# A change to a kernel

A Trainium2 kernel in raw Bass. Each change is traced through the code before it is run; then its result is given, and at the end why.

## The inputs

From the reference program:

~~~python
D_MODEL = 1024
BATCH = 1
SEQ = 128
DEPTH = 2
DEC_BATCH = 1
DEC_SEQ = 256
PAST_LEN = 128
GRID_W = 64
D_CONV = 512
CONV_WIDTH = 31
N_HEADS_B = 4
HEAD_DIM_B = 64
D_ATTN = N_HEADS_B * 2 * HEAD_DIM_B
D_IN_EVEN = 2 * D_CONV + 3 * D_ATTN
D_MIX_OUT = D_CONV + D_ATTN
N_FOURIER_GROUPS = 4
N_EXPERT_GROUPS = 4
EXPERTS_PER_GROUP = 4
N_EXPERTS = N_EXPERT_GROUPS * EXPERTS_PER_GROUP
TOP_K_IN_GROUP = 2
D_EXPERT = 512
ROPE_BASE = 10000.0
Q_BLOCK = 128
N_ATTN_LAYERS = (DEPTH + 1) // 2
N_FOURIER_LAYERS = DEPTH // 2
EPS = 1e-6
kernel_name = 'hybrid_diffusion_conv_diffattn_fnet_hmoe_step'
~~~

The reference program's inputs, by name, type and shape:

~~~text
x_prompt: float32 [1, 128, 1024]
x_sample: float32 [1, 256, 1024]
cache_k: float32 [1, 1, 128, 4, 128]
cache_v: float32 [1, 1, 128, 4, 128]
c: float32 [1, 1024]
c_ctx: float32 [1024]
w_mod: float32 [2, 1024, 6144]
b_mod: float32 [2, 6144]
norm1_g: float32 [2, 1024]
norm2_g: float32 [2, 1024]
w_in_even: float32 [1, 1024, 2560]
conv_w: float32 [1, 31, 512]
conv_b: float32 [1, 512]
conv_ln_g: float32 [1, 512]
conv_ln_b: float32 [1, 512]
lambda_q1: float32 [1, 64]
lambda_k1: float32 [1, 64]
lambda_q2: float32 [1, 64]
lambda_k2: float32 [1, 64]
subln_g: float32 [1, 128]
w_out_even: float32 [1, 1024, 1024]
w_fnet: float32 [1, 1024, 1024]
w_router_group: float32 [2, 1024, 4]
b_router_group: float32 [2, 4]
w_router_expert: float32 [2, 1024, 16]
b_router_expert: float32 [2, 16]
w_gate_exp: float32 [2, 16, 1024, 512]
w_up_exp: float32 [2, 16, 1024, 512]
w_down_exp: float32 [2, 16, 512, 1024]
final_norm_g: float32 [1024]
~~~

## The kernel

This version passes the check below. Parts that the changes do not touch are left out, as marked.

~~~python
import numpy as np
import concourse.bass as bass
from concourse import mybir
from contextlib import ExitStack
D = 1024
TOK = 384
TB = 3
NE = 16
SLOTS = 2 * TOK
# ... lines 10 to 15 stand in the diff
ZL = ZS + 256 + PAD
CL = ZL - 2 * PAD
# ... lines 18 to 23 stand in the diff
def ring(g):
    return g + sum(n for n, a in zip(PLAIN_N, (WOUT, MOE0, WF)) if g >= a)
def plain_ring(q):
    part = sum(q >= q0 for q0 in PLAIN_0) - 1
    return PLAIN_AT[part] + q - PLAIN_0[part]
C_ID, C_TRI, C_ONE = 0, 128, 256
# ... lines 30 to 35 left out
C_N = 619
# ... lines 37 to 73 left out
def build(nc, x_prompt, x_sample, cache_k, cache_v, c, c_ctx, w_mod, b_mod, norm1_g, norm2_g, w_in_even,
# ... lines 75 to 78 left out
    f32, f32r, i32 = mybir.dt.float32, mybir.dt.float32r, mybir.dt.int32
    ACT, ALU, AX = mybir.ActivationFunctionType, mybir.AluOpType, mybir.AxisListType
    ds = bass.ds
    ctx = ExitStack()
    with ctx:
        def sem(name):
            return ctx.enter_context(nc.semaphore(name))
        at = [16512]
        def place(name, words, dt=f32, shape=None, over=None):
            off = over if over is not None else at[0]
            if over is None:
                at[0] += -(-4 * words // 32) * 32
            return nc.alloc_sbuf_tensor_at(name, [128] + list(shape or [words]), dt, offset=off)
        raw = place("raw", RAW * UNIT, f32, [RAW, UNIT])
        H = place("H", SPL * UNIT, f32r, [SPL, UNIT])
        L = place("L", SPL * UNIT, f32r, [SPL, UNIT])
        y = place("y", 3 * D, f32, [3, D])
        o_h = at[0]
        h = place("h", 3 * D, f32, [3, D])
        o_th, o_tl = at[0], at[0] + 12 * D
        hTh = place("hTh", 3 * D, f32r, [8, TOK])
        hTl = place("hTl", 3 * D, f32r, [8, TOK])
# ... lines 101 to 106 left out
        o_par = at[0]
# ... lines 108 to 112 left out
        wov = place("wov", 2 * UNIT, f32, [2, UNIT], over=o_par)
        o_s = at[0]
# ... lines 115 to 117 left out
        sig = place("sig", 768, f32, [2, TOK])
        end_s = at[0]
        rtmp = place("rtmp", 2048, f32, [4, 512], over=o_par)
# ... lines 121 to 126 stand in the diff
        lgT = place("lgT", TOK, over=o_s + 4096)
        ga = place("ga", 1024, over=o_s + 12288)
        gb = place("gb", 1024, over=o_s + 16384)
        pairs = [(ga, gb), (xg, yrow), (place("ga2", 1024, over=o_th), place("gb2", 1024, over=o_th + 4096))]
        xTo = place("xTo", 1024, f32, [8, 128], over=o_s + 12288)
        hTo = place("hTo", 512, f32, [4, 128], over=o_s + 16384)
        P = place("P", 3072, f32, [2, 2, 768], over=o_s)
        dftt = place("dftt", 2304, over=o_s + 12288)
        mrow_p = [place("mrow_r", 256 * PLAIN_N[1], over=o_s + 12288), place("mrow_c", 256 * PLAIN_N[2], over=o_tl)]
        assert o_s + 12288 + 9216 <= end_s
        cst = place("cst", C_N)
# ... lines 138 to 157 left out
        small = place("small", 160)
        rt = place("rt", 720)
# ... lines 160 to 166 stand in the diff
        ident = cst[:, C_ID:C_ID + 128]
        modd = nc.dram_tensor("modd", [4, 2, 3, D], f32).ap()
        modx = nc.dram_tensor("modx", [3, 2, 3 * D], f32).ap()
        xs = nc.dram_tensor("xs", [SLOTS, D], f32).ap()
        ysl = nc.dram_tensor("ysl", [SLOTS, D], f32).ap()
        s_raw = [sem(f"raw_loaded{i}") for i in range(RAW)]
        s_hi, s_lo, s_unit = sem("unit_rounded"), sem("unit_split"), sem("unit_used")
        s_cst, s_small, s_yin, s_cT = sem("consts_in"), sem("small_in"), sem("y_in"), sem("cond_in")
# ... lines 175 to 180 left out
        s_sq, s_rstd, s_h = sem("sq_sum"), sem("rstd"), sem("h_ready")
# ... lines 182 to 186 left out
        s_atp, s_aT, s_sc, s_nm, s_p = sem("qk_transposed"), sem("qk_T"), sem("scores"), sem("neg_max"), sem("probs")
        s_w, s_wtp, s_wT, s_pv, s_o = sem("weights"), sem("w_transposed"), sem("w_T"), sem("pv"), sem("o_out")
        s_lam, s_le, s_rso, s_on = sem("lam_dots"), sem("lam_exp"), sem("o_rstd"), sem("o_normed")
        s_tap = sem("taps_added")
        s_conv, s_ztp, s_zv, s_rsz, s_zn, s_zs = (sem("conv_done"), sem("z_transposed"), sem("z_var"), sem("z_rstd"),
                                                 sem("z_normed"), sem("z_silu"))
        s_yo, s_y = sem("proj_added"), sem("y_ready")
        s_wrin, s_wrh, s_wrl, s_lg = sem("router_in"), sem("router_hi"), sem("router_lo"), sem("logits")
# ... lines 195 to 202 stand in the diff
        s_ga, s_gu = [sem(f"pair_gathered{t}") for t in range(TB)], sem("pair_used")
        s_dft, s_s1, s_Pa, s_Pd, s_s2 = sem("dft_in"), sem("dft_stage1"), sem("P_act"), sem("P_dve"), sem("dft_stage2")
        s_fh, s_fl = sem("f_hi"), sem("f_lo")
        s_out, s_hold = sem("out_stored"), sem("pool_held")
        s_dch, s_pch, s_ach = sem("dve_chain"), sem("pool_chain"), sem("act_chain")
        OV = [{n: sem(f"ov{l}_{n}") for n in ("g", "i", "u", "tp", "xt", "sg", "hid", "htp", "ht", "y", "st")}
              for l in range(2)]
# ... lines 210 to 215 stand in the diff
        @block.sync
        def _(sp):
            def freed(r):
                for n, a, q0 in zip(PLAIN_N, PLAIN_AT, PLAIN_0):
                    if a <= r < a + n:
                        return s_plain, q0 + r - a + 1
                return s_lo, r - sum(n for n, a in zip(PLAIN_N, PLAIN_AT) if a < r) + 1
# ... lines 223 to 229 stand in the diff
                return w_mod[l].rearrange("(p k) n -> p k n", p=128)[:, :, col]
            def overflow_loads(l):
                O = OV[l]
# ... lines 233 to 238 stand in the diff
                                n0 = 6 * NE * (b - 1)
                                if u == 0:
                                    sp.wait_ge(O["i"], e + (17 * (b - 1) + 1))
                                if u >= 2:
                                    sp.wait_ge(O["u"], e * 6 + (n0 + u - 1))
                                sp.dma_start(wov[:, u % 2, :], expert_src(l, e, u)).then_inc(O["w"][u % 2], 16)
# ... lines 245 to 251 left out
            def mod_loads(q0, q1):
                for q in range(q0, q1):
                    m = q // 12 + 1
                    c0 = 3 * D * (m % 2) + 256 * (q % 12)
                    load(plain_ring(q), mod_src(m // 2, slice(c0, c0 + 256)), k=8)
            mod_loads(0, 18)
            wout = w_out_even[0].rearrange("(p k) n -> p k n", p=128)
            for j in range(4):
# ... lines 260 to 270 stand in the diff
                if l == 0:
                    mod_loads(33, 36)
                    wfn = w_fnet[0].rearrange("(k p) n -> p k n", p=128)
                    for j in range(4):
                        load(ring(WF + j), wfn[:, :, 256 * j:256 * j + 256], k=8)
        def hold(pool, signal, value):
            pool.wait_ge(signal, value)
            pool.sem_inc(s_hold, 1)
        def overflow_pool(pool, l):
            O = OV[l]
            pool.wait_ge(s_mx, l + 1)
            cnt = pool.value_load(mxi[0:1, 0:1], min_val=0, max_val=TOK)
            with pool.If(cnt > 128):
                for b in (1, 2):
                    with pool.Fori(0, NE) as e:
                        n0 = NE * (b - 1)
                        hold(pool, O["i"], e + (17 * (b - 1) + 1))
                        pool.indirect_dma_start(
                            out=xg[:], out_offset=None, in_=xs,
                            in_offset=bass.IndirectOffsetOnAxis(ap=gix[:, 0:1], axis=0),
                            bounds_check=SLOTS - 1, oob_is_err=False).then_inc(O["g"], 16)
# ... lines 292 to 297 left out
        def _(pool):
# ... lines 299 to 326 left out
            def finish(m):
                l, s = divmod(m, 2)
                if m > 1:
                    pool.wait_ge(s_mdone, 16 * (m - 1))
                gain = (norm1_g, norm2_g)[s][l].rearrange("(x n) -> x n", n=128)
                bias = b_mod[l, 3 * D * s:3 * D * (s + 1)].rearrange("(x n) -> x n", n=128)
                link(nc.gpsimd.memset(mgain[0:48, :], 1.0))
                for i in range(2):
                    if m < 3:
                        pool.wait_ge(s_mxs[i], 96 if m == 1 else 144)
                    else:
                        pool.wait_ge(s_mx3[i], 16)
                if m == 2:
                    pool.wait_ge(s_mx2, 16)
                pool.dma_start(mset[0:48, :], modx[m - 1].rearrange("c (x n) -> (c x) n", n=128)).then_inc(s_mset, 16)
                for cond in range(2):
                    pool.dma_start(mbias[24 * cond:24 * cond + 24, :], bias).then_inc(s_mset, 16)
                    pool.dma_start(mgain[24 * cond + 8:24 * cond + 16, :], gain).then_inc(s_mset, 16)
                pool.wait_ge(s_mset, 80 * m)
                link(nc.gpsimd.tensor_tensor(mset[0:48, :], mset[0:48, :], mbias[0:48, :], ALU.add))
                link(nc.gpsimd.tensor_scalar(mset[0:48, :], mset[0:48, :], cst[0:48, C_SC:C_SC + 1], None, ALU.add))
                link(nc.gpsimd.tensor_tensor(mset[0:48, :], mset[0:48, :], mgain[0:48, :], ALU.mult))
                pool.dma_start(modd[m].rearrange("c k (x n) -> (c k x) n", n=128), mset[0:48, :]).then_inc(s_mdone, 16)
# ... lines 350 to 356 left out
            for l in range(2):
# ... lines 358 to 396 left out
                root(small[:, 3:6], small[:, 0:3], small[:, 6:9], 1.0 / D, 3, s_rstd)
                nc.gpsimd.memset(xg[:], 0.0).then_inc(s_zp, 1)
                pool.wait_ge(s_route, l + 1)
                for t in range(TB):
                    for k in range(2):
# ... lines 402 to 431 stand in the diff
                    for k, dst in enumerate(pairs[t]):
                        pool.indirect_dma_start(
# ... lines 434 to 439 stand in the diff
                else:
                    pool.dma_start(par[:, 0, 0, :], final_norm_g.partition_broadcast(128)).then_inc(s_par, 16)
# ... lines 442 to 451 left out
        def _(pe):
            def mm(out, a, b, start, stop):
                return nc.tensor.matmul(out, a, b, start=start, stop=stop)
            def mm3(out, ah, al, bh, bl, first, last):
                mm(out, ah, bh, first, False)
                mm(out, al, bh, False, False)
                return mm(out, ah, bl, False, last)
            def wait_unit(g, i=None):
                pe.wait_ge(s_lo, g + 1 if i is None else i * 6 + (g + 1))
            def unit(g, k):
                return (H[:, g % SPL, :].rearrange("p (k n) -> p k n", k=k),
                        L[:, g % SPL, :].rearrange("p (k n) -> p k n", k=k))
            def mod():
                with pe.Fori(0, 2) as i:
                    for u in range(6):
                        wait_unit(MOD0 + u, i)
                        wh, wl = unit(MOD0 + u, 8)
# ... lines 469 to 507 left out
            for l in range(2):
# ... lines 509 to 649 left out
                tri, one = cst[:, C_TRI:C_TRI + 128], cst[:, C_ONE:C_ONE + 128]
# ... lines 651 to 653 left out
                last.then_inc(s_cum, 1)
                if l == 0:
# ... lines 656 to 696 stand in the diff
                with pe.If(cnt > 128):
                    for b in (1, 2):
                        with pe.Fori(0, NE) as e:
                            n0 = NE * (b - 1)
                            pe.wait_ge(O["g"], e * 16 + 16 * (n0 + 1))
                            v = xg[:].rearrange("p (c k) -> p k c", k=8)
# ... lines 703 to 706 left out
                            for u in range(6):
# ... lines 708 to 715 left out
                                if u < 4:
                                    w = wov[:, u % 2, :].rearrange("p (k n) -> p k n", k=4)
                                    for k in range(4):
                                        kk = 4 * (u % 2) + k
                                        last = mm(ps[:, 2 + u // 2, :], xTo[:, kk, :], w[:, k, :], kk == 0, kk == 7)
                                else:
                                    w = wov[:, u % 2, :].rearrange("p (k n) -> p k n", k=2)
                                    for k in range(2):
                                        kk = 2 * (u - 4) + k
# ... lines 725 to 730 left out
        def overflow_act(act, l):
            O = OV[l]
            act.wait_ge(s_mx, l + 1)
            cnt = act.value_load(mxi[0:1, 0:1], min_val=0, max_val=TOK)
            with act.If(cnt > 128):
                for b in (1, 2):
                    with act.Fori(0, NE) as e:
# ... lines 738 to 745 left out
                        act.wait_ge(O["htp"], e + (n0 + 1))
                        nc.scalar.activation(hTo[:], ps[:, 4, :].rearrange("p (k n) -> p k n", k=4), ACT.Copy).then_inc(O["ht"], 1)
                        act.wait_ge(O["u"], e * 6 + (6 * n0 + 6))
                        for o in range(2):
                            nc.scalar.activation(yrow[:, 512 * o:512 * o + 512], ps[:, 5 + o, :], ACT.Copy).then_inc(O["y"], 1)
        @block.scalar
        def _(act):
# ... lines 753 to 759 stand in the diff
                for t in range(TB):
                    if added is not None:
# ... lines 762 to 764 left out
                    nc.scalar.activation(h[:, t, :], y[:, t, :], ACT.Square, accum_out=small[:, t:t + 1]).then_inc(s_sq, 1)
# ... lines 766 to 799 left out
            def keep_rows(q, part, banks):
                act.wait_ge(s_plain, q + 1)
                c0 = 256 * (q - PLAIN_0[part])
                nc.scalar.activation(mrow_p[part - 1][0:2, c0:c0 + 256], ps[0:2, banks[q % 2], 0:256], ACT.Copy).then_inc(s_pev, 1)
            def store_rows(q0, q1, part, stored):
                act.wait_ge(s_pev, q1)
                c0 = 256 * (q0 - PLAIN_0[part])
                act.dma_start(modx[q0 // 12, :, 256 * (q0 % 12):256 * (q0 % 12 + q1 - q0)],
                              mrow_p[part - 1][0:2, c0:c0 + 256 * (q1 - q0)]).then_inc(stored, 16)
            for l in range(2):
                if l == 0:
                    act.wait_ge(s_yin, 16 * 13)
                    act.wait_ge(s_mrow, 1)
                    squares()
# ... lines 814 to 824 left out
                    for j in range(6):
                        act.wait_ge(s_unit, WIN + 4 + j + 1)
                        if j < 4:
                            dst = h[:, :, 256 * j:256 * j + 256]
                        else:
                            dst = vt[:, :, 256 * (j - 4):256 * (j - 4) + 256]
# ... lines 831 to 849 left out
                    for u in range(12):
# ... lines 851 to 861 left out
                        dst = cat[:, t, 512 + 128 * hd:640 + 128 * hd]
# ... lines 863 to 873 left out
                else:
# ... lines 875 to 879 left out
                    for j in range(SPL):
                        split(WF + j)
                    for q in range(4):
                        act.wait_ge(s_s1, q + 1)
                        for jj in range(2):
                            nc.scalar.activation(
                                P[:, q % 2, jj, :].rearrange("p (s n) -> p s n", s=2)[:, :, 128:384],
                                ps[:, 2 * jj + 1, :].rearrange("p (s n) -> p s n", s=2), ACT.Copy).then_inc(s_Pa, 1)
                        if q:
                            f_hi(q - 1)
                    f_hi(3)
                    for j in range(4):
                        split(WF + j + SPL)
                act.wait_ge(s_y, 2 * l + 1)
                act.wait_ge(s_kv, 32)
                squares()
                if l == 0:
                    for q in range(*SEG[0]):
                        keep_rows(q, 1, PLAIN_BANKS[1])
                act.wait_ge(s_wrin, 32 * (l + 1))
                nc.scalar.activation(wrh[:], wr[:], ACT.Copy).then_inc(s_wrh, 1)
                t_hi(2 + l)
                act.wait_ge(s_lgT, l + 1)
                nc.scalar.activation(lgT[0:20, :], ps[0:20, 6, 0:TOK], ACT.Copy).then_inc(s_lgc, 1)
# ... lines 904 to 907 left out
                if l == 0:
                    for q in range(SEG[1][0], SEG[2][1]):
# ... lines 910 to 947 stand in the diff
                        keep_rows(q, 2, PLAIN_BANKS[1])
            squares(3)
            for t in range(TB):
                act.wait_ge(s_h, 12 + t + 1)
                dst = y_prompt[0] if t == 0 else y_sample[0, 128 * (t - 1):128 * t, :]
                act.dma_start(dst, h[:, t, :]).then_inc(s_out, 16)
# ... lines 954 to 1034 left out
        def _(dve):
            n = [0]
            def link(ins):
                n[0] += 1
                ins.then_inc(s_dch, 1)
                dve.wait_ge(s_dch, n[0])
            def rest(g, i=None):
                dve.wait_ge(s_hi, g + 1 if i is None else i * 6 + (g + 1))
                nc.vector.tensor_tensor(L[:, g % SPL, :], raw[:, ring(g) % RAW, :], H[:, g % SPL, :].bitcast(f32),
                                        ALU.subtract).then_inc(s_lo, 1)
            def t_lo(r):
                for j in range(6):
                    dve.wait_ge(s_th, 6 * r + j + 1)
                    t, b = divmod(j, 2)
                    hs = (slice(None), slice(4 * b, 4 * b + 4), slice(128 * t, 128 * t + 128))
                    nc.vector.tensor_tensor(hTl[hs], ps[:, j, :].rearrange("p (k n) -> p k n", k=4),
                                            hTh[hs].bitcast(f32), ALU.subtract).then_inc(s_tl, 1)
            def mod():
                dve.wait_ge(s_bmod, 16)
                for u in range(12):
                    dve.wait_ge(s_unit, MOD0 + u + 1)
                    col = slice(256 * u, 256 * u + 256)
# ... lines 1057 to 1073 left out
            def project(g0):
                dve.wait_ge(s_gate, 16 if g0 == WOUT else 48)
                for j in range(4):
                    dve.wait_ge(s_unit, g0 + j + 1)
                    c0 = slice(256 * j, 256 * j + 256)
                    for t in range(TB):
                        ins = nc.vector.tensor_tensor(tmp3[:, t, :], ps[:, 4 * (j % 2) + t, 0:256], par[:, 2, min(t, 1), c0], ALU.mult)
                        if t < 2:
                            ins.then_inc(s_dch, 1)
                            n[0] += 1
                        else:
                            ins.then_inc(s_yo, 1)
                    dve.wait_ge(s_dch, n[0])
                    dve.wait_ge(s_yo, (0 if g0 == WOUT else 4) + j + 1)
                    link(nc.vector.tensor_tensor(y[:, :, c0], y[:, :, c0], tmp3[:], ALU.add))
                    if j == 3:
                        nc.vector.memset(rt[:, 719:720], 0.0).then_inc(s_y, 1)
                    if g0 == WF or j == 0:
                        rest(g0 + j + SPL)
            dve.wait_ge(s_sil, 2)
            nc.vector.tensor_tensor(cL[:], cS[:], cH[:].bitcast(f32), ALU.subtract).then_inc(s_cs, 1)
            for g in range(SPL):
                rest(g)
            for l in range(2):
                if l == 0:
                    mod()
                    dve.wait_ge(s_yin, 16 * 13)
                    for i in range(2):
                        last = nc.vector.scalar_tensor_tensor(out=rt[:, 64 * i:64 * i + 64], in0=lamv[:, 2 * i, :], scalar=1.0,
# ... lines 1103 to 1125 left out
                    def taps(t0, t1):
                        for tap in range(t0, t1):
                            if tap:
                                dve.wait_ge(s_tap, 4 * tap)
                            for cc in range(4):
                                src = zpad[:, cc, tap:tap + CL]
                                if tap == 0:
                                    ins = nc.vector.tensor_scalar(conv[:, cc, :], src, cw[:, cc, 0:1], cw[:, cc, 31:32],
# ... lines 1134 to 1169 left out
                    for u in range(12):
                        t, hd = divmod(u, 4)
                        x = cat[:, t, 512 + 128 * hd:640 + 128 * hd]
                        last = nc.vector.scalar_tensor_tensor(out=x, in0=x, scalar=small[:, 24 + u:25 + u], in1=sub[:],
# ... lines 1174 to 1189 left out
                else:
# ... lines 1191 to 1194 left out
                    for q in range(4):
# ... lines 1196 to 1200 left out
                        for f in ([q - 1] if q else []) + ([3] if q == 3 else []):
                            for oc in range(2):
                                dve.wait_ge(s_fh, 2 * f + oc + 1)
                                nc.vector.tensor_tensor(hTl[:, 2 * f + oc, :], ps[:, 4 + 2 * (f % 2) + oc, 0:TOK],
                                                        hTh[:, 2 * f + oc, :].bitcast(f32), ALU.subtract).then_inc(s_fl, 1)
                    project(WF)
                norm(2 * l + 1)
                dve.wait_ge(s_wrh, l + 1)
# ... lines 1209 to 1257 stand in the diff
                        with dve.Fori(0, NE) as e:
# ... lines 1259 to 1265 stand in the diff
                    ga, gb = pairs[t]
                    link(nc.vector.tensor_scalar(ga[:], ga[:], rt[:, 306 + t:307 + t], None, ALU.mult))
# ... lines 1268 to 1304 left out
~~~

## The check

Each version is built for the chip and then run in the instruction-level simulator with its race detector on. The run must end, and the outputs must be finite and agree with the reference within bounds. A version can fail by a data race, a semaphore race, a deadlock, NaN or inf, wrong values, a read of memory that it has not written, or a refusal by the build. The simulator fills memory that was never written with NaN and refuses most reads of bytes that still belong to an earlier tile. The race detector takes semaphore waits and drains, with what follows from them, as order. Queue order serves between TensorE's matmuls and transposes, except in the row-tile case below; on another engine it does not order a compute instruction's write after an earlier compute instruction's read, whatever the distance. It also counts as data races, when nothing orders them, two engines on one PSUM bank and 32-partition quadrant, reads included; two matmuls from different row tiles of one tiling mode into one bank and quadrant; and two Pool instructions in which different Q7 cores both read or both write the same 16 partitions, the cores being counted from each operand's start partition. A wait on an engine's compute instruction covers its earlier compute instructions. Most reads of SBUF or PSUM bytes last written under another tensor's name are refused, padding included.

## Change 1, to the kernel above

~~~diff
--- before.py
+++ after.py
@@ -10,6 +10,7 @@
 F = 512
 UNIT = 2048
 RAW, SPL = 6, 3
+SPLM = 4
 PAD = 15
 TAPS = 31
 ZS = 2 * PAD + 128
@@ -18,6 +19,8 @@
 EPS = 1e-6
 BIG = 100000.0
 MOD0, WIN, WOUT, MOE0, WF, MOE1, END = 0, 12, 22, 26, 122, 126, 222
+def first_of(e):
+    return 6 * e - 2 if e else 0
 PLAIN_N = (18, 9, 9)
 PLAIN_AT = (WOUT, MOE0 + PLAIN_N[0], WF + PLAIN_N[0] + PLAIN_N[1])
 PLAIN_0 = (0, PLAIN_N[0], PLAIN_N[0] + PLAIN_N[1])
@@ -121,6 +124,9 @@
         tmp3 = place("tmp3", 768, f32, [3, 256], over=o_s)
         gn = place("gn", D, over=o_h)
         xg = place("xg", 1024, over=o_s)
+        xg1 = place("xg1", 1024, over=o_h)
+        Hx = place("Hx", UNIT, f32r, over=o_par)
+        Lx = place("Lx", UNIT, f32r, over=o_par + 4 * UNIT)
         sg = place("sg", 512, over=o_s + 4096)
         hid = place("hid", 512, over=o_s + 6144)
         yrow = place("yrow", 1024, over=o_s + 8192)
@@ -160,7 +166,6 @@
         di = place("di", 8, i32)
         gtab = place("gtab", 52, i32)
         gix = place("gix", 8, i32)
-        six = place("six", 8, i32)
         mxi = place("mxi", 8, i32)
         assert at[0] <= 229344, at[0]
         ps = ctx.enter_context(nc.psum_tensor("ps", [128, 8, 512], f32))
@@ -195,8 +200,8 @@
         s_lgT, s_lgc = sem("logits_T"), sem("logits_T_copied")
         s_mx = sem("largest_count")
         s_rg, s_re, s_sel, s_cum, s_route = sem("gate_in"), sem("gate_exp"), sem("selected"), sem("counted"), sem("routed")
-        s_xsc, s_gi, s_xg, s_xtp, s_xth, s_xtl = (sem("x_scattered"), sem("idx_ready"), sem("x_gathered"),
-                                                 sem("x_transposed"), sem("x_hi"), sem("x_lo"))
+        s_xsc, s_xtp, s_xth, s_xtl = sem("x_scattered"), sem("x_transposed"), sem("x_hi"), sem("x_lo")
+        s_xg = [sem(f"x_gathered{i}") for i in range(2)]
         s_sg, s_hid, s_htp, s_hth, s_htl = sem("silu_gate"), sem("hidden"), sem("hid_transposed"), sem("hid_hi"), sem("hid_lo")
         s_yev, s_ysc = sem("y_evac"), sem("y_scattered")
         s_rd, s_re2 = sem("top2_diff"), sem("top2_exp")
@@ -210,6 +215,9 @@
         for l in range(2):
             OV[l]["w"] = [sem(f"ov{l}_w{i}") for i in range(2)]
         wexp = [t.rearrange("l e (p k) n -> l e p (k n)", p=128) for t in (w_gate_exp, w_up_exp, w_down_exp)]
+        def hi_lo(n, k):
+            a, b = (H[:, n % SPLM, :], L[:, n % SPLM, :]) if n % SPLM < SPL else (Hx[:], Lx[:])
+            return a.rearrange("p (k n) -> p k n", k=k), b.rearrange("p (k n) -> p k n", k=k)
         def expert_src(l, e, u):
             return wexp[u // 2][l, ds(e, 1), :, (u % 2) * UNIT:(u % 2 + 1) * UNIT].rearrange("a p n -> p (a n)")
         block = ctx.enter_context(nc.Block())
@@ -223,7 +231,7 @@
             def load(r, src, k=None, i=None):
                 if r >= RAW:
                     done, n = freed(r - RAW)
-                    sp.wait_ge(done, n if i is None else i * 6 + n)
+                    sp.wait_ge(done, n if i is None else i * 12 + n)
                 dst = raw[:, r % RAW, :]
                 sp.dma_start(dst.rearrange("p (k n) -> p k n", k=k) if k else dst, src).then_inc(s_raw[r % RAW], 16)
             def mod_src(l, col):
@@ -233,6 +241,7 @@
                 sp.wait_ge(s_mx, l + 1)
                 cnt = sp.value_load(mxi[0:1, 0:1], min_val=0, max_val=TOK)
                 with sp.If(cnt > 128):
+                    sp.wait_ge(s_unit, (MOE0, MOE1)[l] + 6 * NE)
                     for b in (1, 2):
                         with sp.Fori(0, NE) as e:
                             for u in range(6):
@@ -260,11 +269,20 @@
                 load(ring(WOUT + j), wout[:, :, 256 * j:256 * j + 256], k=8)
             mod_loads(18, 27)
             for l, base in enumerate((MOE0, MOE1)):
-                for u in range(6):
-                    load(ring(base + u), expert_src(l, 0, u))
-                with sp.Fori(0, NE - 1) as e:
-                    for u in range(6):
-                        load(ring(base + 6 + u), expert_src(l, e + 1, u), i=e)
+                def loads_of(e, at, i=None):
+                    for j in range(4):
+                        load(ring(base + first_of(at) + j), expert_src(l, e, j), i=i)
+                    for j in range(2 if at else 0):
+                        load(ring(base + first_of(at) + 4 + j), expert_src(l, e - 1, 4 + j), i=i)
+                loads_of(0, 0)
+                loads_of(1, 1)
+                with sp.Fori(0, 6) as i:
+                    loads_of(2 * i + 2, 2, i)
+                    loads_of(2 * i + 3, 3, i)
+                loads_of(14, 14)
+                loads_of(15, 15)
+                for j in range(2):
+                    load(ring(base + 94 + j), expert_src(l, 15, 4 + j))
                 if l == 0:
                     mod_loads(27, 33)
                 overflow_loads(l)
@@ -402,30 +420,31 @@
                         pool.indirect_dma_start(
                             out=xs, out_offset=bass.IndirectOffsetOnAxis(ap=di[:, 3 * k + t:3 * k + t + 1], axis=0),
                             in_=h[:, t, :], in_offset=None, bounds_check=SLOTS - 1, oob_is_err=False).then_inc(s_xsc, 16)
-                if l == 0:
-                    pool.dma_start(yrow[:, 0:8], consts[:, 0:8]).then_inc(s_ysc, 16)
-                def gather(k):
-                    hold(pool, s_gi, k + 1)
+                def gather(e):
                     pool.indirect_dma_start(
-                        out=xg[:], out_offset=None, in_=xs,
-                        in_offset=bass.IndirectOffsetOnAxis(ap=gix[:, 0:1], axis=0),
-                        bounds_check=SLOTS - 1, oob_is_err=False).then_inc(s_xg, 16)
+                        out=(xg, xg1)[e % 2][:], out_offset=None, in_=xs,
+                        in_offset=bass.IndirectOffsetOnAxis(ap=gtab[:, e:e + 1], axis=0),
+                        bounds_check=SLOTS - 1, oob_is_err=False).then_inc(s_xg[e % 2], 16)
+                def scatter(e):
+                    pool.wait_ge(s_yev, 2 * (NE * l + e + 1))
+                    pool.indirect_dma_start(
+                        out=ysl, out_offset=bass.IndirectOffsetOnAxis(ap=gtab[:, e:e + 1], axis=0),
+                        in_=yrow[:], in_offset=None, bounds_check=SLOTS - 1, oob_is_err=False).then_inc(s_ysc, 16)
                 pool.wait_ge(s_zp, l + 2)
+                pool.wait_ge(s_mx, l + 1)
                 pool.wait_ge(s_xsc, 96 * (l + 1))
-                gather(18 * l)
-                def rows_of(e, between=None):
-                    gather(e + (18 * l + 1))
-                    if between is not None:
-                        finish(between)
-                    hold(pool, s_yev, e * 2 + (32 * l + 2))
-                    pool.indirect_dma_start(
-                        out=ysl, out_offset=bass.IndirectOffsetOnAxis(ap=six[:, 0:1], axis=0),
-                        in_=yrow[:], in_offset=None, bounds_check=SLOTS - 1, oob_is_err=False).then_inc(s_ysc, 16)
-                with pool.Fori(0, NE - 1) as e:
-                    rows_of(e)
-                rows_of(NE - 1, between=2 if l == 0 else None)
-                pool.wait_ge(s_xg, 16 * 17 * (l + 1))
-                pool.wait_ge(s_ysc, 16 * (16 * (l + 1) + 1))
+                gather(0)
+                gather(1)
+                for e in range(NE):
+                    if e + 2 < NE:
+                        pool.wait_ge(s_xtp, NE * l + e + 1)
+                        gather(e + 2)
+                    if e == NE - 2 and l == 0:
+                        finish(2)
+                    if e:
+                        scatter(e - 1)
+                scatter(NE - 1)
+                pool.wait_ge(s_ysc, 256 * (l + 1))
                 overflow_pool(pool, l)
                 pool.wait_ge(s_mx3[0], 16)
                 for t in range(TB):
@@ -434,6 +453,7 @@
                             out=dst[:], out_offset=None, in_=ysl,
                             in_offset=bass.IndirectOffsetOnAxis(ap=di[:, 3 * k + t:3 * k + t + 1], axis=0),
                             bounds_check=SLOTS - 1, oob_is_err=False).then_inc(s_ga[t], 16)
+                pool.wait_ge(s_unit, (MOE0, MOE1)[l] + 6 * NE)
                 if l == 0:
                     pool.wait_ge(s_mdone, 32)
                     load_par(2)
@@ -656,41 +676,73 @@
                     for q in range(*SEG[2]):
                         plain(q, PLAIN_BANKS[2])
                     pe.wait_ge(s_pev, SEG[2][1])
-                def x_transposes():
-                    v = xg[:].rearrange("p (c k) -> p k c", k=8)
+                base = MOE0 if l == 0 else MOE1
+                def count(n, i, by):
+                    return n if i is None else i * (2 * by) + n
+                def x_transposes(e, i=None):
+                    pe.wait_ge(s_xg[e % 2], count(16 * (NE // 2 * l + e // 2 + 1), i, 8))
+                    v = (xg, xg1)[e % 2][:].rearrange("p (c k) -> p k c", k=8)
                     for k in range(8):
                         last = nc.tensor.transpose(ps[:, k // 4, 128 * (k % 4):128 * (k % 4) + 128], v[:, k, :], ident)
                     last.then_inc(s_xtp, 1)
-                base = MOE0 if l == 0 else MOE1
-                pe.wait_ge(s_xg, 16 * (17 * l + 1))
-                x_transposes()
-                with pe.Fori(0, NE) as e:
-                    pe.wait_ge(s_xtl, e * 2 + (34 * l + 2))
-                    for u in range(4):
-                        wait_unit(base + u, e)
-                        wh, wl = unit(base + u, 4)
-                        for k in range(4):
-                            kk = 4 * (u % 2) + k
-                            last = mm3(ps[:, 2 + u // 2, :], hTh[:, kk, 0:128], hTl[:, kk, 0:128], wh[:, k, :], wl[:, k, :],
-                                       kk == 0, kk == 7)
-                        last.then_inc(s_unit, 1)
-                    pe.wait_ge(s_xg, e * 16 + 16 * (17 * l + 2))
-                    x_transposes()
-                    pe.wait_ge(s_hid, e + (16 * l + 1))
+                def hid_transposes(e, i=None):
+                    pe.wait_ge(s_hid, count(NE * l + e + 1, i, 1))
                     v = hid[:].rearrange("p (c k) -> p k c", k=4)
                     for k in range(4):
                         last = nc.tensor.transpose(ps[:, 4, 128 * k:128 * k + 128], v[:, k, :], ident)
                     last.then_inc(s_htp, 1)
-                    pe.wait_ge(s_htl, e + (16 * l + 1))
-                    for u in range(4, 6):
-                        wait_unit(base + u, e)
-                        wh, wl = unit(base + u, 2)
-                        for k in range(2):
-                            kk = 2 * (u - 4) + k
-                            for o in range(2):
-                                last = mm3(ps[:, 5 + o, :], hTh[:, kk, 128:256], hTl[:, kk, 128:256],
-                                           wh[:, k, 512 * o:512 * o + 512], wl[:, k, 512 * o:512 * o + 512], kk == 0, kk == 3)
-                        last.then_inc(s_unit, 1)
+                def into_hidden(e, u, i=None):
+                    n = first_of(e) + u
+                    pe.wait_ge(s_lo, count(base + n + 1, i, 6))
+                    wh, wl = hi_lo(n, 4)
+                    xc = slice(128 * (e % 2), 128 * (e % 2) + 128)
+                    for k in range(4):
+                        kk = 4 * (u % 2) + k
+                        last = mm3(ps[:, 2 + u // 2, :], hTh[:, kk, xc], hTl[:, kk, xc], wh[:, k, :], wl[:, k, :],
+                                   kk == 0, kk == 7)
+                    last.then_inc(s_unit, 1)
+                def out_of_hidden(e, u, i=None):
+                    n = first_of(e + 1) + 4 + u if e + 1 < NE else 6 * NE - 2 + u
+                    pe.wait_ge(s_lo, count(base + n + 1, i, 6))
+                    wh, wl = hi_lo(n, 2)
+                    for k in range(2):
+                        kk, hk = 2 * u + k, 4 * (e % 2) + 2 * u + k
+                        for o in range(2):
+                            last = mm3(ps[:, 5 + o, :], hTh[:, hk, 256:384], hTl[:, hk, 256:384],
+                                       wh[:, k, 512 * o:512 * o + 512], wl[:, k, 512 * o:512 * o + 512], kk == 0, kk == 3)
+                    last.then_inc(s_unit, 1)
+                def expert(e, i=None):
+                    pe.wait_ge(s_xtl, count(2 * (NE * l + e + 1), i, 2))
+                    if e or l:
+                        pe.wait_ge(s_sg, count(NE * l + e, i, 1))
+                    into_hidden(e, 0, i)
+                    into_hidden(e, 1, i)
+                    if e + 1 < NE:
+                        x_transposes(e + 1, i)
+                    if e or l:
+                        pe.wait_ge(s_hid, count(NE * l + e, i, 1))
+                    into_hidden(e, 2, i)
+                    into_hidden(e, 3, i)
+                    if e:
+                        pe.wait_ge(s_htl, count(NE * l + e, i, 1))
+                        if e > 1 or l:
+                            pe.wait_ge(s_yev, count(2 * (NE * l + e - 1), i, 2))
+                        out_of_hidden(e - 1, 0, i)
+                    hid_transposes(e, i)
+                    if e:
+                        out_of_hidden(e - 1, 1, i)
+                x_transposes(0)
+                expert(0)
+                expert(1)
+                with pe.Fori(0, 6) as i:
+                    expert(2, i)
+                    expert(3, i)
+                expert(14)
+                expert(15)
+                pe.wait_ge(s_htl, NE * (l + 1))
+                pe.wait_ge(s_yev, 2 * (NE * (l + 1) - 1))
+                out_of_hidden(15, 0)
+                out_of_hidden(15, 1)
                 O = OV[l]
                 pe.wait_ge(s_mx, l + 1)
                 cnt = pe.value_load(mxi[0:1, 0:1], min_val=0, max_val=TOK)
@@ -753,7 +805,9 @@
             def split(g, i=None):
                 n = 16 * (ring(g) // RAW + 1)
                 act.wait_ge(s_raw[ring(g) % RAW], n if i is None else i * 16 + n)
-                if g >= SPL:
+                if WF <= g < WF + SPL:
+                    act.wait_ge(s_unit, WF)
+                elif g >= SPL:
                     act.wait_ge(s_unit, g - SPL + 1 if i is None else i * 6 + (g - SPL + 1))
                 nc.scalar.activation(H[:, g % SPL, :], raw[:, ring(g) % RAW, :], ACT.Copy).then_inc(s_hi, 1)
             def squares(added=None, beside=None):
@@ -910,38 +964,72 @@
                         keep_rows(q, 1, PLAIN_BANKS[2])
                     store_rows(18, 24, 1, s_mx2)
                     store_rows(24, 27, 1, s_mx3[0])
-                    for u in range(SPL):
-                        split(MOE0 + u)
-                def x_hi(v):
-                    act.wait_ge(s_xtp, v)
+                base = MOE0 if l == 0 else MOE1
+                def count(n, i, by):
+                    return n if i is None else i * (2 * by) + n
+                def split_unit(n, i=None):
+                    r = ring(base + n)
+                    act.wait_ge(s_raw[r % RAW], count(16 * (r // RAW + 1), i, 16))
+                    if n < SPLM:
+                        act.wait_ge(s_unit, base)
+                        if n == SPL:
+                            act.wait_ge(s_h, 6 * l + 6)
+                    else:
+                        act.wait_ge(s_unit, count(base + n - SPLM + 1, i, 6))
+                    nc.scalar.activation(hi_lo(n, 1)[0][:, 0, :], raw[:, r % RAW, :], ACT.Copy).then_inc(s_hi, 1)
+                def x_hi(e, i=None):
+                    act.wait_ge(s_xtp, count(NE * l + e + 1, i, 1))
                     for b in range(2):
-                        nc.scalar.activation(hTh[:, 4 * b:4 * b + 4, 0:128],
+                        nc.scalar.activation(hTh[:, 4 * b:4 * b + 4, 128 * (e % 2):128 * (e % 2) + 128],
                                              ps[:, b, :].rearrange("p (k n) -> p k n", k=4), ACT.Copy).then_inc(s_xth, 1)
-                base = MOE0 if l == 0 else MOE1
-                x_hi(v=17 * l + 1)
-                def expert(e, more):
-                    nc.scalar.activation(small[:, 159:160], cst[:, C_ONE:C_ONE + 1], ACT.Silu).then_inc(s_ach, 1)
-                    def sp_(u):
-                        if more or u < 3:
-                            split(base + u + SPL, e)
-                    sp_(0)
-                    sp_(1)
-                    act.wait_ge(s_unit, e * 6 + (base + 2))
+                def silu_gate(e, i=None):
+                    act.wait_ge(s_unit, count(base + first_of(e) + 2, i, 6))
+                    if e or l:
+                        act.wait_ge(s_hid, count(NE * l + e, i, 1))
                     nc.scalar.activation(sg[:], ps[:, 2, :], ACT.Silu).then_inc(s_sg, 1)
-                    sp_(2)
-                    x_hi(v=e + (17 * l + 2))
-                    act.wait_ge(s_htp, e + (16 * l + 1))
-                    nc.scalar.activation(hTh[:, 0:4, 128:256], ps[:, 4, :].rearrange("p (k n) -> p k n", k=4),
-                                         ACT.Copy).then_inc(s_hth, 1)
-                    sp_(3)
-                    sp_(4)
-                    act.wait_ge(s_unit, e * 6 + (base + 6))
+                def hid_hi(e, i=None):
+                    act.wait_ge(s_htp, count(NE * l + e + 1, i, 1))
+                    nc.scalar.activation(hTh[:, 4 * (e % 2):4 * (e % 2) + 4, 256:384],
+                                         ps[:, 4, :].rearrange("p (k n) -> p k n", k=4), ACT.Copy).then_inc(s_hth, 1)
+                def y_rows(e, i=None):
+                    act.wait_ge(s_unit, count(base + (first_of(e + 1) + 6 if e + 1 < NE else 6 * NE), i, 6))
+                    if e or l:
+                        act.wait_ge(s_ysc, count(16 * (NE * l + e), i, 16))
                     for o in range(2):
                         nc.scalar.activation(yrow[:, 512 * o:512 * o + 512], ps[:, 5 + o, :], ACT.Copy).then_inc(s_yev, 1)
-                    sp_(5)
-                with act.Fori(0, NE - 1) as e:
-                    expert(e, True)
-                expert(NE - 1, False)
+                def expert(e, i=None):
+                    n = first_of(e) + SPLM
+                    split_unit(n, i)
+                    split_unit(n + 1, i)
+                    silu_gate(e, i)
+                    if e + 1 < NE:
+                        x_hi(e + 1, i)
+                    split_unit(n + 2, i)
+                    split_unit(n + 3, i)
+                    if e and n + 4 < 6 * NE:
+                        split_unit(n + 4, i)
+                    hid_hi(e, i)
+                    if e and n + 5 < 6 * NE:
+                        split_unit(n + 5, i)
+                    if e:
+                        y_rows(e - 1, i)
+                if l == 0:
+                    for u in range(SPLM):
+                        split_unit(u)
+                    x_hi(0)
+                else:
+                    x_hi(0)
+                    for u in range(SPLM):
+                        split_unit(u)
+                expert(0)
+                expert(1)
+                with act.Fori(0, 6) as i:
+                    nc.scalar.activation(small[:, 159:160], cst[:, C_ONE:C_ONE + 1], ACT.Silu).then_inc(s_ach, 1)
+                    expert(2, i)
+                    expert(3, i)
+                expert(14)
+                expert(15)
+                y_rows(15)
                 overflow_act(act, l)
                 if l == 0:
                     for q in range(27, 31):
@@ -1209,49 +1297,62 @@
                 nc.vector.tensor_tensor(wrl[:], wr[:], wrh[:].bitcast(f32), ALU.subtract).then_inc(s_wrl, 1)
                 t_lo(2 + l)
                 route(dve, link, l)
-                nc.vector.tensor_copy(gix[:, 0:1], gtab[:, 0:1]).then_inc(s_gi, 1)
-                if l == 0:
-                    for u in range(SPL):
-                        rest(MOE0 + u)
                 base = MOE0 if l == 0 else MOE1
-                def x_lo(v):
+                def count(n, i, by):
+                    return n if i is None else i * (2 * by) + n
+                def rest_unit(n, i=None):
+                    dve.wait_ge(s_hi, count(base + n + 1, i, 6))
+                    a, b = hi_lo(n, 1)
+                    nc.vector.tensor_tensor(b[:, 0, :], raw[:, ring(base + n) % RAW, :], a[:, 0, :].bitcast(f32),
+                                            ALU.subtract).then_inc(s_lo, 1)
+                def x_lo(e, i=None):
+                    xc = slice(128 * (e % 2), 128 * (e % 2) + 128)
                     for b in range(2):
-                        dve.wait_ge(s_xth, v * 2 + (b - 1))
-                        nc.vector.tensor_tensor(hTl[:, 4 * b:4 * b + 4, 0:128], ps[:, b, :].rearrange("p (k n) -> p k n", k=4),
-                                                hTh[:, 4 * b:4 * b + 4, 0:128].bitcast(f32), ALU.subtract).then_inc(s_xtl, 1)
-                def index(dst, col, done=None):
-                    ins = nc.vector.tensor_copy(dst[:, 0:1], gtab[:, ds(col, 1)])
-                    if done is not None:
-                        ins.then_inc(done, 1)
-                def expert(e, more):
-                    def rest_(u):
-                        if more or u < 3:
-                            rest(base + u + SPL, e)
-                    for u in range(3):
-                        rest_(u)
-                    dve.wait_ge(s_sg, e + (16 * l + 1))
-                    dve.wait_ge(s_unit, e * 6 + (base + 4))
+                        dve.wait_ge(s_xth, count(2 * (NE * l + e) + b + 1, i, 2))
+                        nc.vector.tensor_tensor(hTl[:, 4 * b:4 * b + 4, xc], ps[:, b, :].rearrange("p (k n) -> p k n", k=4),
+                                                hTh[:, 4 * b:4 * b + 4, xc].bitcast(f32), ALU.subtract).then_inc(s_xtl, 1)
+                def hidden(e, i=None):
+                    dve.wait_ge(s_sg, count(NE * l + e + 1, i, 1))
+                    dve.wait_ge(s_unit, count(base + first_of(e) + 4, i, 6))
                     nc.vector.tensor_tensor(hid[:], ps[:, 3, :], sg[:], ALU.mult).then_inc(s_hid, 1)
-                    x_lo(e + (17 * l + 2))
-                    index(gix, e + 2, s_gi)
-                    dve.wait_ge(s_ysc, e * 16 + 16 * (16 * l + 1))
-                    index(six, e)
-                    dve.wait_ge(s_hth, e + (16 * l + 1))
-                    nc.vector.tensor_tensor(hTl[:, 0:4, 128:256], ps[:, 4, :].rearrange("p (k n) -> p k n", k=4),
-                                            hTh[:, 0:4, 128:256].bitcast(f32), ALU.subtract).then_inc(s_htl, 1)
-                    for u in range(3, 6):
-                        rest_(u)
-                x_lo(17 * l + 1)
-                nc.vector.tensor_copy(gix[:, 0:1], gtab[:, 1:2]).then_inc(s_gi, 1)
-                with dve.Fori(0, NE - 1) as e:
-                    expert(e, True)
-                expert(NE - 1, False)
+                def hid_lo(e, i=None):
+                    dve.wait_ge(s_hth, count(NE * l + e + 1, i, 1))
+                    kc = slice(4 * (e % 2), 4 * (e % 2) + 4)
+                    nc.vector.tensor_tensor(hTl[:, kc, 256:384], ps[:, 4, :].rearrange("p (k n) -> p k n", k=4),
+                                            hTh[:, kc, 256:384].bitcast(f32), ALU.subtract).then_inc(s_htl, 1)
+                def expert(e, i=None):
+                    n = first_of(e) + SPLM
+                    rest_unit(n, i)
+                    rest_unit(n + 1, i)
+                    if e + 1 < NE:
+                        x_lo(e + 1, i)
+                    rest_unit(n + 2, i)
+                    hidden(e, i)
+                    rest_unit(n + 3, i)
+                    if e and n + 4 < 6 * NE:
+                        rest_unit(n + 4, i)
+                    hid_lo(e, i)
+                    if e and n + 5 < 6 * NE:
+                        rest_unit(n + 5, i)
+                if l == 0:
+                    for u in range(SPLM):
+                        rest_unit(u)
+                    x_lo(0)
+                else:
+                    x_lo(0)
+                    for u in range(SPLM):
+                        rest_unit(u)
+                expert(0)
+                expert(1)
+                with dve.Fori(0, 6) as i:
+                    expert(2, i)
+                    expert(3, i)
+                expert(14)
+                expert(15)
                 O = OV[l]
                 cnt = dve.value_load(mxi[0:1, 0:1], min_val=0, max_val=TOK)
                 with dve.If(cnt > 128):
                     for b in (1, 2):
-                        if b == 1:
-                            dve.wait_ge(s_gi, 18 * (l + 1))
                         if b == 2:
                             dve.wait_ge(O["i"], 17)
                         nc.vector.tensor_copy(gix[:, 0:1], gtab[:, 17 * b:17 * b + 1]).then_inc(O["i"], 1)
@@ -1259,7 +1360,7 @@
                             dve.wait_ge(O["sg"], e + (NE * (b - 1) + 1))
                             nc.vector.tensor_tensor(hid[:], ps[:, 3, :], sg[:], ALU.mult).then_inc(O["hid"], 1)
                             dve.wait_ge(O["st"], e * 16 + 16 * (NE * (b - 1) + 1))
-                            index(gix, e + (17 * b + 1), O["i"])
+                            nc.vector.tensor_copy(gix[:, 0:1], gtab[:, ds(e + (17 * b + 1), 1)]).then_inc(O["i"], 1)
                 dve.wait_ge(s_gate, 32 * (l + 1))
                 for t in range(TB):
                     dve.wait_ge(s_ga[t], 32 * (l + 1))
~~~

### Trace

1. The hunks, in order.
- Constants: `SPLM = 4`, `first_of(e) = 6e-2` (0 for e=0).
- Placement: `xg1` over `o_h`, which is where `h` lies; `Hx`, `Lx` over `o_par`; `six` goes.
- Semaphores: `s_gi` goes and `s_xg` becomes a pair. `hi_lo` maps unit n to slot n%4.
- Sync: the loop step becomes 12 units; overflow loads wait on `s_unit`; down-projection units are queued one expert late.
- Pool: `gather(e)` alternates `xg`/`xg1` and reads `gtab` directly; `scatter` trails by one expert; `load_par(2)` waits on `s_unit`.
- PE: experts are pipelined, with x in hTh columns 0:128/128:256 and hidden in 256:384.
- ACT: `split` gains a WF case; `split_unit`, `silu_gate`, `hid_hi`, `y_rows` are new.
- DVE: `rest_unit`, `hidden`, `hid_lo` are new; the overflow index copy is inlined.

2. Unit order. Expert 0 loads units 0..3. Expert 1 loads 4..7, then the down halves of expert 0 as 8, 9. Expert 2 has first_of=10: 10..13, then 14, 15. Expert 15 has 88..93, and 94, 95 end it. PE uses 8 and 9 through `first_of(1) + 4 + u`, and 94, 95 through `6 * NE - 2 + u`. All 96 agree.

3. Do the loop strides hold? One trip is two experts, 12 units. `i * 12 + n` fits `s_lo`. Each of six raw slots takes two loads a trip, 32 increments, and `count(..., 16)` adds 32i. 12%4=0 and 12%6=0, so slots repeat. Trip 0 begins at unit 10, trip 5 ends at expert 13 (units 76..81). The strides close.

4. Does `s_lo` rise in unit order? DVE does 0..3, then 4..7 at e=0, 8..13 at e=1, 14..19 at e=2, 86..91 at e=14 and 92..95 at e=15, where the guards `n + 4 < 6 * NE` and `n + 5 < 6 * NE` cut it off. ACT splits in the same order. At layer 0 the count entering is 26=MOE0, since `project(WOUT)` rests only unit 25. Layer 0 closes.

5. Could PE deadlock in the pipeline? For e=2, PE finishes units 0, 1 of the expert (10, 11), then transposes expert 3, then needs units 12, 13. ACT needs `s_unit` for slot reuse: unit 14 needs `base+11`, given by PE after unit 10; unit 15 needs unit 11. `silu_gate` needs base+12, after unit 11. `hid_transposes` waits on `s_hid`, which needs no unit of PE later than 13. Unit 8 (of expert 0) was split at e=1. No cycle appears. At the tail, `y_rows(15)` waits on `6 * NE`, which PE reaches.

6. PSUM. Bank 2 rewrite waits on `s_sg`, bank 3 on `s_hid`, banks 5 and 6 on `s_yev`, bank 4 on the previous `s_htl`. Banks 0 and 1 for expert e+1 follow PE's wait on `s_xtl` of e, DVE's last reader. These close. For `hTh` hidden halves alternating by e%2, the earlier reader is followed through `s_htp`, which comes after it on PE. Closed.

7. Gather buffers: who writes `xg1` before its first read? `nc.gpsimd.memset(xg[:], 0.0).then_inc(s_zp, 1)` writes `xg` only. No printed line clears `xg1`. Its writer is `gather(1)`, with `bounds_check=SLOTS - 1, oob_is_err=False`: rows whose index is out of bounds are skipped and left as they were. Under `xg1` lies `h`, written as `h` by the norm.

8. Are rows of expert 1 skipped? The build of `gtab` is in lines left out. The printed evidence: 768 assignments spread over 16 experts average 48 rows against 128 gather rows. The overflow pass scatters with the same kind of table for blocks 1 and 2 of every expert, and an index past an expert's count must be out of range there, or it would overwrite another expert's rows in `ysl`. `xg` was zeroed every layer before its first gather, which only matters if a gather leaves rows unwritten. If column 1 of `gtab` is masked in the same way, about 80 of the 128 partitions of `xg1` keep bytes of `h`.

9. Does anything fill them before a read? `x_transposes(1)` runs inside `expert(0)`: it waits `s_xg[1] >= 16`, then reads all 128 partitions, `v = (xg, xg1)[e % 2][:]`. The gather's completion says only that the DMA is done. If the check counts the skipped rows as still those of `h`, the first read meets bytes last written under `h`, which it refuses. Numerically they would be finite and their results dropped at scatter; the refusal does not depend on values. The scatter from `h` is ordered before by `s_xsc`, so this is not a race.

10. Layer 1 weight prefetch. Unchanged ACT code has `for j in range(4): split(WF + j + SPL)`, that is 125..128, and `project(WF)` rests 125..128. So units 0..2 of MOE1 are already split, `s_hi` = `s_lo` = 129. Layer 1 then runs `for u in range(SPLM): split_unit(u)` and `rest_unit(u)` again. Is that harmless? `s_lo >= 127` is long met, so sync loads unit 6 (ring 168) into raw slot 0 while ACT rereads slot 0 for unit 0. PE's `into_hidden(0)` at 127 is likewise met, and reads H slot 0 while ACT may rewrite it. The counts run three ahead from there. This is a data race, at layer 1.

11. `Hx`/`Lx` over `o_par`: unit 3 waits `s_h` at 6l+6, so the norm's read of `par` is done; `wov` loads and `load_par(2)` wait on `s_unit`. Whether `route` uses `rtmp` (same bytes) lies in lines left out. Operands: f32r tiles written by ACT and DVE are of the same kind as `H` and `L`. `gtab` as an index column is int32 in SBUF, and `s_mx` orders it. The Trainium skill on DMA (DMA: Bandwidth & Descriptors) makes the completion semaphore the order between dependent DMAs, and the `s_ysc` wait at 256(l+1) supplies it before the gathers from `ysl`.

12. Weighing. The layer 1 double split is plain in the printed lines and rules out a pass. The unfilled rows of `xg1` come a whole layer earlier, at the first transposes of expert 1, on every schedule, if `gtab` masks short experts; the zeroing of `xg` points to that. The forecast is a refused read of bytes still belonging to `h`, with the layer 1 data race as the next candidate.

Verdict before the run: it reads memory that it has not written, or goes out of bounds (chance of passing: 4 in 100).

### Result

The version failed with a data race.

~~~text
RaceCondition: Single-core race (core 0)
READ(raw_49) without proper synchronization with prior op WRITE(raw_49) that updates raw_loaded0 to 464, but this READ only waited on raw_loaded0 >= 448. The prior op is SDMA packets on HWDGE queue of SP (qSPDynamicHW) engines 0,1,2,3,4,5,6,7,8,9,10,11,12,13,14,15 (#168 on engine 0).
Prior Instruction I-489 :  SP DMACopy wait:S[unit_split]>=127 out=[dt.float32@raw_49_set:[[12288, 128], [1, 2048]]] in=[dt.float32@in_w_up_exp_set+8912896:[[4096, 128], [1, 2048]]] queue=qSPDynamicHW mode=Copy oob_is_err=True cce_op=AluOpType.bypass single_packet=False ant_dge_precooked=True  update:S[raw_loaded0]+=16
Current Instruction I-5964 : ACT Activation wait:S[unit_used]>=126 out=[dt.float32r@H_50_set:[[6144, 128], [1, 2048]]] in=[dt.float32@raw_49_set:[[12288, 128], [1, 2048]], 0, 1, 0] func=ActivationFunctionType.Copy  update:S[unit_rounded]++1
~~~

## Trying a fix

Step 10 found this fault: I-5964, `split_unit(0)` at layer 1, rereads slot 0 for raw_loaded0 >= 448, while I-489 loads unit 6 after unit_split >= 127, raising it to 464. Layer 1 must split and subtract only unit 3, keeping the earlier prefetch.

~~~diff
--- before.py
+++ after.py
@@ -1020,6 +1020,5 @@
                 else:
                     x_hi(0)
-                    for u in range(SPLM):
-                        split_unit(u)
+                    split_unit(SPL)
                 expert(0)
                 expert(1)
@@ -1341,6 +1340,5 @@
                 else:
                     x_lo(0)
-                    for u in range(SPLM):
-                        rest_unit(u)
+                    rest_unit(SPL)
                 expert(0)
                 expert(1)
~~~

Units 126 to 128 already lie in `H` and `L` slots 0 to 2, which `hi_lo` names for units 0 to 2. Unit 3 now raises `s_hi` and `s_lo` from 129 to 130, so later counts and raw-slot waits agree. `Hx` keeps its waits on `s_unit` and `s_h`. The remaining risk is the unseen end of layer 1: `s_ach` now rises six times in each layer's expert loop, and left-out waits may count it. A pass is likely. Chance of passing: 84 in 100.

The patched version passed the check.

The run confirms the cure, in the simulator, not on a chip: with the patch each of MOE1's units 0 to 2 is split and subtracted once, in the Fourier part. Both edits passed together, so neither is proven alone. No overlap or other part of the change is given up, and no order is added. The `s_ach` remark was a guess at left-out waits; the pass shows no failure from it.

## Why change 1 failed

The rule is from the code: a count may free a slot only after the slot's last reader. The waits of the loads take one rise of `s_lo` per unit, so a second preparation of a unit reads its raw slot after the count that frees the slot.

Before the change, `split(MOE0 + u)` and `rest(MOE0 + u)` stood only under `if l == 0`.

A chip would be harmed (not run): ACT could round expert 1's weights where expert 0's belong.

The trace in hindsight. Step 10 found the fault with the right numbers. Step 12 went wrong: it put above it a refusal that it stated only "if `gtab` masks short experts", so a conditional suspicion outranked a certainty.

Step 8 took column 1 as masked like the overflow blocks, and the left-out lines that build `gtab` do mask it. The patched version keeps those `xg1` lines and passes, so the refused read that step 9 expected does not occur in the check. The zeroing of `xg`, which steps 8 and 12 took for a sign of the mask, is no proof of one. The first message also lies in layer 1, after layer 0 had read `xg1`.

To carry over. When a change lets a guarded prologue, such as one under `if l == 0`, run on every pass, look for earlier code that already does its work on the other passes, and check that each count which frees a slot still comes after the slot's last read. Rank a fault proven from printed lines above one that needs an unseen table.
